# A change to a kernel

A Trainium2 kernel in Tile for eight cores. Each change is traced through the code before it is run; then its result is given, and at the end why.

## The inputs

From the reference program:

~~~python
D_MODEL = 2048
BATCH = 1
SEQ = 512
DEPTH = 1
D_MIX = D_MODEL
D_LRU = D_MIX // 2
D_RWKV = D_MIX - D_LRU
LRU_HEADS = 4
LRU_HEAD_DIM = D_LRU // LRU_HEADS
CONV_WIDTH = 4
LRU_C = 8.0
RWKV_HEAD_DIM = 64
RWKV_HEADS = D_RWKV // RWKV_HEAD_DIM
W_LORA = 64
A_LORA = 64
G_LORA = 160
RWKV_PROJ_W = 3 * D_RWKV + W_LORA + A_LORA + G_LORA
IN_W = 2 * D_LRU + RWKV_PROJ_W
D_FF = -(-8 * D_MODEL // (3 * 256)) * 256
N_MOD = 6
RMS_EPS = 1e-6
GN_EPS = 64e-5
L2_EPS = 1e-12
kernel_name = "hybrid_rglru_rwkv7_adaln_layer"
_IN_SPLITS = [D_LRU, 2 * D_LRU]
_RWKV_SPLITS = [int(s) for s in np.cumsum([D_RWKV, D_RWKV, D_RWKV, W_LORA, A_LORA])]
_first_inputs = setup_float32
~~~

The reference program's inputs, by name, type and shape, before any split over the cores:

~~~text
x: bfloat16 [1, 512, 2048]
c: bfloat16 [1, 2048]
w_ada: bfloat16 [1, 2048, 12288]
b_ada: bfloat16 [1, 12288]
norm_mix_g: bfloat16 [1, 2048]
w_in: bfloat16 [1, 2048, 5408]
conv_w: bfloat16 [1, 4, 1024]
conv_b: bfloat16 [1, 1024]
lru_wa: bfloat16 [1, 4, 256, 256]
lru_ba: bfloat16 [1, 1024]
lru_wx: bfloat16 [1, 4, 256, 256]
lru_bx: bfloat16 [1, 1024]
lru_lambda: bfloat16 [1, 1024]
rwkv_mu: bfloat16 [1, 3360]
rwkv_w0: bfloat16 [1, 1024]
rwkv_w2: bfloat16 [1, 64, 1024]
rwkv_a0: bfloat16 [1, 1024]
rwkv_a2: bfloat16 [1, 64, 1024]
rwkv_g2: bfloat16 [1, 160, 1024]
rwkv_k_k: bfloat16 [1, 1024]
rwkv_k_a: bfloat16 [1, 1024]
rwkv_r_k: bfloat16 [1, 16, 64]
rwkv_ln_g: bfloat16 [1, 1024]
rwkv_ln_b: bfloat16 [1, 1024]
w_out: bfloat16 [1, 2048, 2048]
norm_ffn_g: bfloat16 [1, 2048]
w_gu: bfloat16 [1, 2048, 11264]
w_down: bfloat16 [1, 5632, 2048]
final_norm_g: bfloat16 [2048]
~~~

## The kernel

This version passes the check below. Parts that the changes do not touch are left out, as marked.

~~~python
import concourse.bass as bass
from concourse import mybir
BF = mybir.dt.bfloat16
F32 = mybir.dt.float32
ACT = mybir.ActivationFunctionType
OP = mybir.AluOpType
AX = mybir.AxisListType
R8 = ("core_a", "core_b", "hbm")
GRP = [list(range(8))]
P = 128
T = 512
EXPM = -0.6065306597126334
K = 1024
def input_shard_spec():
    row = (None, R8)
    return {
        "norm_mix_g": row, "norm_ffn_g": row, "final_norm_g": (R8,),
        "conv_b": row, "lru_ba": row, "lru_bx": row, "lru_lambda": row,
        "rwkv_w0": row, "rwkv_a0": row, "rwkv_k_k": row, "rwkv_k_a": row,
        "rwkv_ln_g": row, "rwkv_ln_b": row,
        "conv_w": (None, None, R8), "rwkv_r_k": (None, R8, None),
        "rwkv_w2": (None, None, R8), "rwkv_a2": (None, None, R8), "rwkv_g2": (None, None, R8),
# ... lines 23 to 26 left out
def bc(ap, shape):
    return ap.broadcast_to(shape)
def kernel(tc, ins, outs):
    nc = tc.nc
    v, s, g, pe, sy = nc.vector, nc.scalar, nc.gpsimd, nc.tensor, nc.sync
# ... lines 32 to 36 left out
    ):
        EN = mybir.EngineType
# ... lines 39 to 41 left out
        def B(i, shape=None, dt=F32):
            cnt[0] += 1
            return psp.tile(shape or [P, 512], dt, name=f"b{i}_{cnt[0]}", offset=i * 2 * K)
        def L(shape, dt, name, off):
            return big.tile(shape, dt, name=name, offset=int(off * K))
# ... lines 47 to 53 left out
        wlo = L([P, 16, 288], BF, "wlo", 64.5)
# ... lines 55 to 59 left out
        ya = L([P, 8, T], BF, "ya", 94)
        yb = L([P, 8, T], BF, "yb", 102)
        u_all = L([P, 8, T], BF, "u_all", 110)
        wout = L([P, 16, 256], BF, "wout", 118)
        lo_all = L([P, 3, 8, 64], BF, "lo_all", 126)
        idf = cst.tile([P, P], F32, name="idf")
        idb = cst.tile([P, P], BF, name="idb")
        nidb = cst.tile([P, P], BF, name="nidb")
        bdb = cst.tile([P, P], BF, name="bdb")
        cent = cst.tile([P, P], BF, name="cent")
        bd64 = cst.tile([P, P], BF, name="bd64")
        onb = cst.tile([P, P], BF, name="onb")
        onf = cst.tile([P, P], F32, name="onf")
        mk2 = cst.tile([P, 2, P], BF, name="mk2")
        mkn = cst.tile([P, P], BF, name="mkn")
        v.memset(onf[:], 1.0)
        v.memset(onb[:], 1.0)
        g.affine_select(out=idf[:], in_=onf[:], pattern=[[1, P]], compare_op=OP.is_equal, fill=0.0, base=0, channel_multiplier=-1)
        for i, cmp in enumerate((OP.is_gt, OP.is_ge)):
            g.affine_select(out=mk2[:, i], in_=onb[:], pattern=[[1, P]], compare_op=cmp, fill=0.0, base=0, channel_multiplier=-1)
        g.affine_select(out=mkn[:], in_=onb[:], pattern=[[-1, P]], compare_op=OP.is_gt, fill=0.0, base=0, channel_multiplier=1)
        pid = nc.partition_id()
        DEP = mybir.DependencyInfo(mybir.DependencyClass.Sync, mybir.DependencyReason.DATA)
        iname = lambda i: getattr(i, "ins", i).name
        raw = lambda i: getattr(i, "ins", i)
        lds = []
        def ld(dst, src, after=(), depth=3):
            i = sy.dma_start(out=dst, in_=src)
            for a_ in after:
                tc.add_manual_dep(raw(i), iname(a_), DEP, reason="order")
            if len(lds) >= depth:
                tc.add_manual_dep(raw(i), iname(lds[-depth]), DEP, reason="throttle")
            lds.append(i)
            return i
        def ldt(dst, src, **kw):
            return sy.dma_start(out=dst, in_=src)
        tokt = cst.tile([1, 16], F32, name="tokt")
        ntok = [0]
        def token():
            i = g.memset(tokt[:, ntok[0]:ntok[0] + 1], 0.0)
            ntok[0] += 1
            return i
        cT = cst.tile([P, 16], BF, name="cT")
        sy.dma_start(out=cT[:], in_=ins["c"][0].rearrange("(p k) -> p k", k=16))
        nrow = cst.tile([4, P], BF, name="nrow")
        s.dma_start(out=nrow[0:2], in_=ins["norm_mix_g"][0].rearrange("(t p) -> t p", p=P))
        s.dma_start(out=nrow[2:4], in_=ins["norm_ffn_g"][0].rearrange("(t p) -> t p", p=P))
        sy.dma_start(out=xo[:], in_=ins["x"][0][ds(pid * 64, 64)])
        wada = ins["w_ada"][0].rearrange("(p k) (m c) -> p k m c", k=16, m=6)
        for m in range(2):
            sy.dma_start(out=wam[:, :, m], in_=wada[:, :, m, ds(pid * 256, 256)])
        brow = cst.tile([6, 256], BF, name="brow")
        sy.dma_start(out=brow[:], in_=ins["b_ada"][0].rearrange("(m c) -> m c", m=6)[:, ds(pid * 256, 256)])
        xin = ins["x"][0].rearrange("(a p) f -> p a f", p=P)
        row2 = cst.tile([14, P], BF, name="row2")
        mu_in = ins["rwkv_mu"]
        g.dma_start(out=row2[0:3], in_=mu_in[0, 0:3072].rearrange("(a x) -> a x", a=3)[:, ds(pid * P, P)])
        g.dma_start(out=row2[3:5], in_=mu_in[0, 3072:3328].rearrange("(a x) -> a x", a=2))
        g.dma_start(out=row2[5:6], in_=mu_in[0:1, 3232:3360])
        for i, n in enumerate(("rwkv_k_k", "rwkv_k_a", "rwkv_w0", "rwkv_a0")):
            g.dma_start(out=row2[6 + i:7 + i], in_=ins[n][0:1])
        g.dma_start(out=row2[10:14], in_=ins["conv_w"][0])
        win = ins["w_in"][0].rearrange("(k p) c -> p k c", p=P)
        def wload(w_, o_, after=(), n=2):
            e_ = 16 // n
            for q in range(n):
                ld(w_[:, q * e_:(q + 1) * e_], win[:, q * e_:(q + 1) * e_, ds(pid * P + o_, P)], after)
        w2p = cst.tile([P, P], BF, name="w2p")
        a2p = cst.tile([P, P], BF, name="a2p")
        g2a = cst.tile([P, P], BF, name="g2a")
        g2b = cst.tile([P, P], BF, name="g2b")
        row3 = cst.tile([7, P], BF, name="row3")
        wa_ = cst.tile([P, 2, P], BF, name="wa_")
        wx_ = cst.tile([P, 2, P], BF, name="wx_")
        xown = cst.tile([P, 4, 256], BF, name="xown")
        fgb = cst.tile([P, 256], BF, name="fgb")
        gfb = cst.tile([P, 256], BF, name="gfb_b")
# ... lines 137 to 146 left out
        mAK = cst.tile([P, 2, 64], BF, name="mAK")
        mAB = cst.tile([P, 2, 64], BF, name="mAB")
        mPN = cst.tile([P, 64], BF, name="mPN")
        id2 = cst.tile([P, 64], BF, name="id2")
        for a in range(2):
            h_ = slice(64 * a, 64 * a + 64)
            v.tensor_copy(mAK[h_], mk2[h_, :, h_])
            v.tensor_scalar(mAB[h_], mk2[h_, :, h_], -1.0, None, OP.mult)
# ... lines 155 to 157 left out
        gne = cst.tile([P, 1], F32, name="gne")
        rme = cst.tile([P, 1], F32, name="rme")
        v.memset(gne[:], 64e-5)
        v.memset(rme[:], 1e-6)
        nhf = cst.tile([P, 1], F32, name="nhf")
        v.memset(nhf[:], -0.5)
        gsa = cst.tile([P, 8, 2, 2], F32, name="gsa")
        shfa = cst.tile([P, 8, 2], BF, name="shfa")
        lo_s = cst.tile([P, 3, 64], BF, name="lo_s")
        cc1 = tc.collective(replica_groups=GRP, shared_outs=[xnA[:], gsa[:], lo_all[:], u_all[:]], sems=9)
        cc = cc1.__enter__()
        sem = list(cc.sems)
        def bcast(cx, dst, src, pat, sm):
            inc = cx.remote_dma_broadcast_einops(dst, src, remote_sem=sm, repeat=pat)
            cx.wait_inc(sm, inc, acquire=[dst])
        cs = cst.tile([P, 16], BF, name="cs")
        s.activation(cs[:], cT[:], ACT.Silu)
        s.preload_act_table_set("sigmoid_and_others")
        ssq = cst.tile([64, 2], F32, name="ssq")
        rsx = cst.tile([64, 1], F32, name="rsx")
# ... lines 178 to 186 left out
        v.tensor_copy(xs[:, 0:8], pxt[:, 0:8])
        s.copy(xs[:, 8:16], pxt[:, 8:16])
        xinc = [cc.remote_dma_broadcast_einops(xnA[:, :, 0:8], xs[:, 0:8], remote_sem=sem[5], repeat="R p k t -> S p R k t")]
        pr1 = B(6)
# ... lines 191 to 193 left out
        col1 = cst.tile([P, 16], F32, name="col1")
# ... lines 195 to 203 left out
        mod4 = cst.tile([P, 2, 2], F32, name="mod4")
        v.tensor_tensor(mod4[:], pa[:, 0:4].rearrange("p (m t) -> p m t", m=2), bada[:, 0:2], OP.add)
        gs = cst.tile([P, 2, 2], F32, name="gs")
        v.scalar_tensor_tensor(gs[:, 0], mod4[:, 1], 1.0, gmx, OP.add, OP.mult)
        v.tensor_copy(gs[:, 1], mod4[:, 0])
        ginc = cc.remote_dma_broadcast_einops(gsa[:], gs[:], remote_sem=sem[0], repeat="R p m t -> S p R m t")
        xinc.append(cc.remote_dma_broadcast_einops(xnA[:, :, 8:16], xs[:, 8:16], remote_sem=sem[8], repeat="R p k t -> S p R k t"))
        t0 = token()
        cc.wait_inc(sem[5], xinc[0], acquire=[xnA[:, :, 0:8]])
        cc.wait_inc(sem[0], ginc, acquire=[gsa[:]])
        cc.wait_inc(sem[8], xinc[1], acquire=[xnA[:, :, 8:16]])
        for q in range(2):
            ld(wlo[:, 8 * q:8 * q + 8], win[:, 8 * q:8 * q + 8, 5120:5408], (t0,))
        wload(wk, 3072)
        ldt(w2p[0:64], ins["rwkv_w2"][0])
        ldt(a2p[64:128], ins["rwkv_a2"][0], depth=4)
        for k in range(16):
            G_ = gsa[:, k // 2, 0, k % 2:k % 2 + 1]
            S_ = gsa[:, k // 2, 1, k % 2:k % 2 + 1]
            o_ = hT[:, k, 2:514].rearrange("p (r t) -> p r t", r=8)
            if k % 3 < 2:
                v.tensor_scalar(o_, xnA[:, :, k], G_, S_, OP.mult, OP.add)
            else:
                s.activation(o_, xnA[:, :, k], ACT.Identity, bias=S_, scale=G_)
        wa2 = L([P, 16, 4, 256], BF, "wa2", 0)
        rec_cm = tc.sbuf_pool(name="rec", bufs=1)
        rec = rec_cm.__enter__()
        def h1(n):
            return rec.tile([P, T], BF, tag="h1", bufs=10, name=n)
        def R_(shape, dt, n):
            return rec.tile(shape, dt, name=n)
        def l2(n):
            return rec.tile([P, T], F32, tag="l2", bufs=5, name=n)
        prf = cst.tile([P, 24], F32, name="prf")
# ... lines 238 to 240 left out
        omu = cst.tile([P, 6], F32, name="omu")
        v.tensor_scalar(omu[:], prf[:, 0:6], -1.0, 1.0, OP.mult, OP.add)
        ka1 = cst.tile([P, 1], F32, name="ka1")
        v.tensor_scalar(ka1[:], prf[:, 7:8], -1.0, 1.0, OP.mult, OP.add)
        def pc(i):
            return prf[:, i:i + 1]
        MU, KK, KA, W0, A0, CW, CB, BA, BX, LAM, LNG, LNB, RKP = 0, 6, 7, 8, 9, 10, 14, 15, 16, 17, 18, 19, 20
        def proj(w_, p_, ks):
            for k in ks:
                pe.matmul(p_[:], lhsT=w_[:, k], rhs=hT[:, k, 2:514], start=k == 0, stop=k == 15)
        def mix(src, i, out, tmp):
            s.activation(tmp[:], src[:], ACT.Identity, scale=omu[:, i:i + 1])
            v.tensor_copy(out[:, 0:1], tmp[:, 0:1])
            v.scalar_tensor_tensor(out[:, 1:T], src[:, 0:T - 1], pc(MU + i), tmp[:, 1:T], OP.mult, OP.add)
# ... lines 255 to 264 left out
        v.tensor_copy(hown[:], hT[:, :, ds(pid * 64 + 1, 65)])
        def warm(n, bank, rhs):
            pdm = B(bank)
            for _ in range(n):
                pe.matmul(pdm[:], lhsT=onb[:], rhs=rhs, start=True, stop=True)
# ... lines 270 to 272 left out
        for i, o_ in enumerate((0, 128, 160)):
# ... lines 274 to 287 left out
        fq = []
        def fill(n):
            for _ in range(n):
                if fq:
                    fq.pop(0)()
        def bg(w_, p_):
            for k in range(16):
                fq.append(lambda k=k: proj(w_, p_, (k,)))
# ... lines 296 to 350 left out
        def low(n):
            return tc.high_priority(offset=-n)
        vm = R_([P, T], BF, "vm")
        pv, pgt, pr = B(5), B(7), B(6)
# ... lines 355 to 365 left out
        hb = cst.tile([P, 2], F32, name="hb")
# ... lines 367 to 369 left out
        AK = R_([P, 2, 2, 4, 64], BF, "AK")
        def rot(n):
            return rec.tile([P, 2, 4, 64], BF, tag=n, bufs=2, name=n)
        def tsl(c):
            return slice(c * 64, c * 64 + 64)
# ... lines 375 to 378 left out
        PN, PT0 = rot("PN"), R_([P, 2, 4, 64], BF, "PT0")
        def pair(dst, w, lf, rf):
            for j in range(4):
                for a in range(2):
                    c = 2 * j + a
                    for h in range(2):
                        pe.matmul(dst[hsl[a], h, w * 256 + j * 64:w * 256 + j * 64 + 64], lhsT=lf(h, c), rhs=rf(h, c), start=True, stop=True)
# ... lines 386 to 395 left out
        def behind(i, j):
            tc.add_manual_dep(raw(i), iname(j), DEP, reason="order")
# ... lines 398 to 402 left out
        rkb = cst.tile([P, P], BF, name="rkb")
        g.tensor_scalar(rkb[:], bdb[:], pc(RKP), None, OP.mult)
        g.tensor_scalar(gl[:], gT[:], pc(LNG), 0.0, OP.mult, OP.add)
        def conv():
            behind(v.tensor_scalar(uf[:], plru[:], pc(CW + 3), pc(CB), OP.mult, OP.add), i_tt)
            for k in range(3):
                d = 3 - k
                v.scalar_tensor_tensor(uf[:, d:T], plru[:, 0:T - d], pc(CW + k), uf[:, d:T], OP.mult, OP.add)
# ... lines 411 to 413 left out
        RA = R_([P, 4, 2, 2, 64], BF, "RA")
        fill(6)
        pTT = B(2, [P, 512])
        pe.matmul(pTT[:], lhsT=idb[:], rhs=TTb[:].rearrange("p h j t -> p (h j t)"), start=True, stop=True, skip_group_check=True)
        PT = PT0
        for st in range(1, 6):
            pPn = B(4)
            pPt = B(3) if st < 5 else None
            for h in range(2):
                for j in range(4):
                    o_ = slice((h * 4 + j) * 64, (h * 4 + j) * 64 + 64)
                    for a in range(2):
                        pe.matmul(pPn[hsl[a], o_], lhsT=PT[hsl[a], h, j], rhs=PN[hsl[a], h, j], start=True, stop=True)
            if pPt is not None:
                for h in range(2):
                    for j in range(4):
                        o_ = slice((h * 4 + j) * 64, (h * 4 + j) * 64 + 64)
                        for a in range(2):
                            pe.matmul(pPt[hsl[a], o_], lhsT=PN[hsl[a], h, j], rhs=PT[hsl[a], h, j], start=True, stop=True)
            fill((5, 5, 6, 6, 5)[st - 1])
            nPN = rot("PN")
            v.tensor_copy(nPN[:].rearrange("p h j t -> p (h j t)"), pPn[:])
            PN = nPN
            if pPt is not None:
                nPT = rot("PT")
                s.copy(nPT[:].rearrange("p h j t -> p (h j t)"), pPt[:])
                PT = nPT
            for h in range(2):
                for j in range(4):
                    o_ = slice((h * 4 + j) * 64, (h * 4 + j) * 64 + 64)
                    for a in range(2):
                        pe.matmul(pTT[hsl[a], o_], lhsT=PN[hsl[a], h, j], rhs=TTb[hsl[a], h, j], start=False, stop=True,
                                  skip_group_check=True)
            if st == 5:
                mix(pr, 0, rm, mixB)
                v.tensor_tensor(ar[:, 1], c8(rm), E3p[:, :, 1:65], OP.mult)
                g.tensor_tensor(rk[:], rm[:], kp[:], OP.mult)
            TTb = rot("TTb")
            s.copy(TTb[:].rearrange("p h j t -> p (h j t)"), pTT[:])
            if st == 1:
                v.tensor_tensor(AK[:, 0], pp4(pAK0, 0), m4(mAK[:, 0]), OP.mult)
                pbt = B(1)
# ... lines 456 to 461 left out
                uinc = cc.remote_dma_broadcast_einops(u_all[:], ub[:], remote_sem=sem[2], repeat="R p t -> S p R t")
                tu_ = token()
            if st == 2:
                mix(pv, 2, vm, mixA)
                pbt = B(0)
                for j in range(4):
                    pe.matmul(pbt[:, j * P:(j + 1) * P], lhsT=bh[:, j * P:(j + 1) * P], rhs=nidb[:], start=True, stop=True)
                s.copy(btok[:].rearrange("p j x -> p (j x)"), pbt[:])
                lt = cst.tile([P, 8], F32, name="lt")
                v.tensor_scalar(lt[:, 0:1], pc(LAM), -1.0, pc(LAM), OP.mult, OP.max)
# ... lines 472 to 484 left out
                v.tensor_scalar(lt[:, 6:7], lt[:, 6:7], -4.0, None, OP.mult)
            if st == 3:
                pbt = B(1)
                for j in range(4):
                    pe.matmul(pbt[:, j * P:(j + 1) * P], lhsT=vm[:, j * P:(j + 1) * P], rhs=cent[:], start=True, stop=True)
                s.copy(vt[:].rearrange("p j x -> p (j x)"), pbt[:])
                pbt = B(0)
                for j in range(4):
                    pe.matmul(pbt[:, j * P:(j + 1) * P], lhsT=kh[:, j * P:(j + 1) * P], rhs=idb[:], start=True, stop=True)
                s.copy(ktok[:].rearrange("p j x -> p (j x)"), pbt[:])
            if st == 4:
                pak = B(0)
                for j in range(4):
                    for h in range(2):
                        o_ = slice((j * 2 + h) * 64, (j * 2 + h) * 64 + 64)
                        for a in range(2):
                            pe.matmul(pak[hsl[a], o_], lhsT=AK[hsl[a], 0, h, j], rhs=vt[hsl[a], j, h * 64:h * 64 + 64], start=True, stop=True)
                v.tensor_copy(RA[:, :, :, 1], pak[:].rearrange("p (j h x) -> p j h x", j=4, h=2))
        wo_in = ins["w_out"][0].rearrange("(k p) c -> p k c", p=P)
        ld(wout[:, 0:8], wo_in[:, 0:8], (tu_,))
        for m in range(3):
            for q in range(2):
                ld(wa2[:, 8 * q:8 * q + 8, m], wada[:, 8 * q:8 * q + 8, 2 + m, ds(pid * 256, 256)])
        ld(xown[:], xin[:, :, ds(pid * 256, 256)])
        ld(wout[:, 8:16], wo_in[:, 8:16])
        ldt(fgb[:], ins["final_norm_g"].rearrange("(o f) -> o f", o=1).broadcast_to([P, 256]), depth=4)
        ldt(gfb[:], ins["b_ada"][0:1, ds(pid * 256 + 5 * 2048, 256)].broadcast_to([P, 256]), depth=4)
        pP1 = B(5, [P, 2, 512])
        pair(pP1, 0, f_bh, f_rr)
        pair(pP1, 1, f_kh, f_rr)
        wguA = L([P, 16, 4, P], BF, "wguA", 32)
        guin = ins["w_gu"][0].rearrange("(k p) c -> p k c", p=P)
        def gload(dst, o_, n, after=(), depth=4):
            for q in range(2):
                src = guin[:, 8 * q:8 * q + 8, ds(pid * 704 + o_, n)]
                ld(dst[:, 8 * q:8 * q + 8], src if n <= P else src.rearrange("p k (m c) -> p k m c", c=P), after, depth)
        UP = 5632
        gload(wguA[:, :, 0:2], 0, 256, (), 3)
        pX = B(3, [P, 4, 2, 128])
        Xb = R_([P, 4, 2, 2, 64], BF, "Xb")
        for j in range(4):
            for h in range(2):
                for a in range(2):
                    pe.matmul(pX[hsl[a], j, h], lhsT=TTb[hsl[a], h, j], rhs=RA[hsl[a], j, h].rearrange("p w x -> p (w x)"),
                              start=True, stop=True)
        for gi in range(2):
            (s.copy if gi == 0 else v.tensor_copy)(
                Xb[:, 2 * gi:2 * gi + 2].rearrange("p j h w x -> p j h (w x)"), pX[:, 2 * gi:2 * gi + 2])
        v.tensor_tensor(AB1[:], pp4(pP1, 0), m4(mAB[:, 1]), OP.mult)
        v.tensor_tensor(AK[:, 1], pp4(pP1, 1), m4(mAK[:, 1]), OP.mult)
        s.preload_act_table_set("gelu_apprx_tanh_and_others")
        fill(5)
        pMN = B(0, [P, 2, 2, 4, 64])
        MT = R_([P, 4, 2, 64], BF, "MT")
        ND = R_([P, 4, 2, 64], F32, "ND")
        RT = R_([P, 4, 2, 64], BF, "RT")
        for j in range(4):
            for h in range(2):
                for a in range(2):
                    W_, XV = Xb[hsl[a], j, h, 0], Xb[hsl[a], j, h, 1]
                    bk, kk_ = btok[hsl[a], j, hsl[h]], ktok[hsl[a], j, hsl[h]]
                    vv = vt[hsl[a], j, hsl[h]]
                    pe.matmul(pMN[hsl[h], a, 0, j], lhsT=W_, rhs=bk, start=True, stop=True)
                    pe.matmul(pMN[hsl[h], a, 1, j], lhsT=bk, rhs=XV, start=True, stop=False)
                    pe.matmul(pMN[hsl[h], a, 1, j], lhsT=kk_, rhs=vv, start=False, stop=True)
        pRT = B(5, [P, 2, 512])
        for j in range(4):
# ... lines 552 to 554 left out
        cc.wait_inc(sem[2], uinc, acquire=[u_all[:]])
        up = R_([P, 2, T], BF, "up")
        v.tensor_copy(up[:], u_all[:, ds((pid // 2) * 2, 2)])
        pgr, pgi = B(4), B(3)
        for p_, w_ in ((pgr, wa_), (pgi, wx_)):
            for k in range(2):
                pe.matmul(p_[:], lhsT=w_[:, k], rhs=up[:, k], start=k == 0, stop=k == 1)
        ge = h1("ge")
        rg, ig, aa, m2 = l2("rg"), l2("ig"), l2("aa"), l2("m2")
        fill(6)
        e4 = eG[:].rearrange("p (j a) -> p a j", a=2)
        ja = lambda t_: t_[:].rearrange("p j a x -> p a j x")
        s.copy(ja(MT), pMN[:, :, 0])
        v.tensor_tensor(ja(RT), pRT[:, :, 0:256].rearrange("p a (j t) -> p a j t", j=4),
                        ar[:, 1].rearrange("p (j a) t -> p a j t", a=2), OP.add)
        v.tensor_tensor(ja(ND), pMN[:, :, 1], bc(e4.unsqueeze(3), [P, 2, 4, 64]), OP.mult)
        def lru1():
            s.activation(rg[:], pgr[:], ACT.Tanh, bias=hb[:, 0:1], scale=0.5)
            s.activation(ig[:], pgi[:], ACT.Tanh, bias=hb[:, 1:2], scale=0.5)
            s.activation(ge[:], pgt[:], ACT.Gelu_apprx_tanh)
            s.preload_act_table_set("natural_log_exp_and_others")
            s.activation(m2[:], rg[:], ACT.Exp, scale=lt[:, 7:8], bias=lt[:, 7:8])
            s.activation(aa[:], rg[:], ACT.Exp, scale=lt[:, 6:7], bias=lt[:, 6:7])
            g.tensor_scalar(ig[:], ig[:], 1.0, 0.5, OP.add, OP.mult)
            v.tensor_scalar(m2[:], m2[:], 1.0, -1e-38, OP.subtract, OP.min)
            g.tensor_tensor(ig[:], ig[:], uf[:], OP.mult)
            s.activation(m2[:], m2[:], ACT.Ln, scale=-1.0)
            s.activation(m2[:], m2[:], ACT.Exp, scale=0.5)
            v.memset(m2[:, 0:1], 1.0)
        ysq = h1("ysq")
        rs = R_([P, T], F32, "rs")
        t1 = R_([P, T], F32, "t1")
        ybo = R_([P, T], BF, "ybo")
        yao = R_([P, T], BF, "yao")
        bvg = R_([P, T], F32, "bvg")
        pY = B(0, [P, 2, 512])
        fsc = cst.tile([P, 1], F32, name="fsc")
        def ylocal(j):
            js = slice(j * 64, j * 64 + 64)
            for h in range(2):
                for a in range(2):
                    pe.matmul(pY[hsl[h], a, js], lhsT=vt[hsl[a], j, hsl[h]], rhs=AK[hsl[a], 1, h, j],
                              start=j == 0, stop=False, skip_group_check=True)
                    pe.matmul(pY[hsl[h], a, js], lhsT=Xb[hsl[a], j, h, 1], rhs=AB1[hsl[a], h, j],
                              start=False, stop=False, skip_group_check=True)
        NDc = ND[:].rearrange("p j a x -> p (j a) x")
        MTc = MT[:].rearrange("p j a x -> p (j a) x")
        RTc = RT[:].rearrange("p j a x -> p (j a) x")
        Sb = rec.tile([P, 64], BF, tag="Sb", bufs=8, name="Sb")
        v.tensor_copy(Sb[:], NDc[:, 0])
        DD = cst.tile([P, 8], F32, name="DD")
        v.tensor_tensor(DD[:, 0:7], eG[:, 0:7], eG[:, 1:8], OP.mult)
        def ft(n):
            return rec.tile([P, 64], F32, tag=n, bufs=2, name=n)
# ... lines 609 to 613 left out
        def ada(m, t):
            for k in range(16):
                pe.matmul(pm[:, m * 2 + t:m * 2 + t + 1], lhsT=wa2[:, k, m, t * P:(t + 1) * P], rhs=cs[:, k:k + 1],
                          start=k == 0, stop=k == 15)
        for c in range(1, 7):
            pS = pSs[:, 64 * c:64 * c + 64]
            ada((c - 1) // 2, (c - 1) % 2)
            if 2 <= c <= 5:
                ylocal(c - 2)
            for h in range(2):
                pe.matmul(pS[hsl[h], 0:64], lhsT=MTc[hsl[h], c], rhs=Sb[hsl[h]], start=True, stop=True)
            Sb = rec.tile([P, 64], BF, tag="Sb", bufs=8, name="Sb")
            Sbs.append(Sb)
# ... lines 627 to 630 left out
            if c < 6:
                qD = ft("qD")
                v.scalar_tensor_tensor(qD[:], pS[:, 0:64], DD[:, c:c + 1], ee[:], OP.mult, OP.add)
            if c == 1:
                lru1()
        assert not fq
        fence = v.tensor_copy(fsc[:], pY[:, 1, 255:256])
        for c in range(1, 8):
            for h in range(2):
                i_ = pe.matmul(pY[hsl[h], c % 2, c // 2 * 64:c // 2 * 64 + 64], lhsT=Sbs[c][hsl[h]], rhs=RTc[hsl[h], c], start=False,
                               stop=True, skip_group_check=True)
                behind(i_, fence)
        cc1.__exit__(None, None, None)
        z_all = L([P, 8, 2, 514], BF, "z_all", 48)
        ssg = cst.tile([8, T], F32, name="ssg")
        cz = tc.collective(replica_groups=GRP, shared_outs=[ya[:], yb[:], shfa[:], z_all[:, :, :, 2:514], ssg[:]], sems=10)
        cc = cz.__enter__()
        sem = list(cc.sems)
        sends = []
        def send(dst, src, pat="R p t -> S p R t"):
            sm = sem[len(sends)]
            sends.append((sm, cc.remote_dma_broadcast_einops(dst, src, remote_sem=sm, repeat=pat), dst))
        def recv(i):
            cc.wait_inc(sends[i][0], sends[i][1], acquire=[sends[i][2]])
        mod6 = cst.tile([P, 3, 2], F32, name="mod6")
        v.tensor_tensor(mod6[:], pm[:, 0:6].rearrange("p (m t) -> p m t", m=3), bada[:, 2:5], OP.add)
        shf = cst.tile([P, 2], BF, name="shf")
        v.tensor_copy(shf[:], mod6[:, 1])
        Gf = cst.tile([P, 2], F32, name="Gf")
        v.scalar_tensor_tensor(Gf[:], mod6[:, 2], 1.0, gfn, OP.add, OP.mult)
        hss = [slice(0, 256), slice(256, 512)]
        pbo = B(5)
        pe.matmul(pbo[:], lhsT=rkb[:], rhs=rk[:], start=True, stop=True)
        pvr = B(2)
        def gna(hf):
            hs = hss[hf]
            yv = pY[:, :, hf * 128:hf * 128 + 128].rearrange("p a (j t) -> p j a t", t=64)
            r4 = lambda t_: t_[:, hs].rearrange("p (j a t) -> p j a t", a=2, t=64)
            s.activation(r4(ysq), yv, ACT.Square)
            pe.matmul(pvr[:, hs], lhsT=bd64[:], rhs=ysq[:, hs], start=True, stop=True)
            s.activation(rs[:, hs], pvr[:, hs], ACT.Ln, bias=gne[:])
            s.activation(rs[:, hs], rs[:, hs], ACT.Exp, scale=-0.5)
            return yv, r4
        def gnb(hf, yv, r4):
            hs = hss[hf]
            v.tensor_tensor(r4(t1), yv, r4(gl), OP.mult)
            v.tensor_tensor(t1[:, hs], t1[:, hs], rs[:, hs], OP.mult)
            v.tensor_tensor(ybo[:, hs], t1[:, hs], bvg[:, hs], OP.add)
        def lru3(hf):
            hs = hss[hf]
            v.tensor_tensor(ig[:, hs], ig[:, hs], m2[:, hs], OP.mult)
            v.tensor_tensor_scan(rg[:, hs], aa[:, hs], ig[:, hs], rg[:, 255:256] if hf else 0.0, OP.mult, OP.add)
            return v.tensor_tensor(yao[:, hs], rg[:, hs], ge[:, hs], OP.mult)
        def bonus(hf, after):
            hs = hss[hf]
            behind(v.tensor_tensor(bvg[:, hs], pbo[:, hs], vm[:, hs], OP.mult), after)
            v.scalar_tensor_tensor(bvg[:, hs], bvg[:, hs], pc(LNB), gT[:, hs], OP.add, OP.mult)
        i_ya = lru3(0)
        y0 = gna(0)
        y1 = gna(1)
        bonus(0, i_ya)
        gnb(0, *y0)
        i_ya = lru3(1)
        bonus(1, i_ya)
        gnb(1, *y1)
        send(shfa[:], shf[:])
        for hf in range(2):
            send(ya[:, :, hss[hf]], yao[:, hss[hf]])
            send(yb[:, :, hss[hf]], ybo[:, hss[hf]])
        for i in range(5):
            recv(i)
        pxo = B(6, [P, 2, 512], BF)
        for t in range(2):
            for q in range(4):
                pe.transpose(pxo[:, t, q * P:(q + 1) * P], xown[:, q, t * P:(t + 1) * P], idb[:])
        xoT = rec.tile([P, 2, 512], BF, name="xoT")
        s.copy(xoT[:], pxo[:])
        warm(5, 4, vm[:])
        def gw(m, k):
            return wguA[:, k, m] if m < 4 else wguB[:, k, m - 4]
        x2T = L([P, 2, T], F32, "x2T", 110)
        zz = L([P, 2, T], BF, "zz", 114)
        sqz = L([P, 2, T], BF, "sqz", 116)
        rsb = L([P, T], F32, "rsb", 126)
        ssl = cst.tile([1, T], F32, name="ssl")
        po = [[B(4), B(7)], [B(3), B(5)]]
        v.tensor_copy(z_all[:, :, :, 1], shfa[:])
        for hf in range(2):
            hs = hss[hf]
            for t in range(2):
                for k in range(8):
                    pe.matmul(po[hf][t][:, 0:256], lhsT=wout[:, k, t * P:(t + 1) * P], rhs=ya[:, k, hs], start=k == 0, stop=False)
            for t in range(2):
                for k in range(8):
                    pe.matmul(po[hf][t][:, 0:256], lhsT=wout[:, 8 + k, t * P:(t + 1) * P], rhs=yb[:, k, hs], start=False, stop=k == 7)
                v.scalar_tensor_tensor(x2T[:, t, hs], po[hf][t][:, 0:256], mod6[:, 0, t:t + 1], xoT[:, t, hs], OP.mult, OP.add)
                s.activation(sqz[:, t, hs], x2T[:, t, hs], ACT.Square)
                v.tensor_scalar(zz[:, t, hs], x2T[:, t, hs], Gf[:, t:t + 1], None, OP.mult)
                if hf == 0:
                    send(z_all[:, :, t, 2:258], zz[:, t, hs])
            if hf == 0:
                zt = token()
            pss = B(6)
            for t in range(2):
                pe.matmul(pss[:, 0:256], lhsT=onb[:], rhs=sqz[:, t, hs], start=t == 0, stop=t == 1)
            s.copy(ssl[0:1, hs], pss[0:1, 0:256])
            if hf:
                send(z_all[:, :, :, 258:514], zz[:, :, hs], "R p t s -> S p R t s")
            send(ssg[0:8, hs], ssl[0:1, hs], "R p t -> S (R p) t")
        for i in range(5, 10):
            recv(i)
        cz.__exit__(None, None, None)
        wguB = L([P, 16, 7, P], BF, "wguB", 64.5)
        gload(wguA[:, :, 2:4], UP, 256, (zt,))
        gload(wguB[:, :, 0, 0:64], 640, 64)
        gload(wguB[:, :, 0, 64:128], UP + 640, 64)
        gload(wguB[:, :, 1:3], 256, 256)
        gload(wguB[:, :, 3:5], UP + 256, 256)
        gload(wguB[:, :, 5], 512, P)
        gload(wguB[:, :, 6], UP + 512, P)
        ld(wa2[:, :, 3], wada[:, :, 5, ds(pid * 256, 256)])
        wd = L([P, 8, 5, 256], BF, "wd", 0)
        wdh = L([P, 4, 256], BF, "wdh", 20)
        x2k = L([P, 4, 256], F32, "x2k", 22)
        wdin = ins["w_down"][0].rearrange("(r q) f -> r q f", r=8)
        wdp = wdin.rearrange("(a b) q f -> b q a f", b=2)
        for b in range(2):
            ld(wdh[64 * b:64 * b + 64], wdp[b, 640:704])
        for r in range(8):
            ld(wd[:, r], wdin[r, 0:640].rearrange("(i p) f -> p i f", p=P))
        rec_cm.__exit__(None, None, None)
        ffn_cm = tc.sbuf_pool(name="ffn", bufs=1)
        ffn = ffn_cm.__enter__()
        act_all = ffn.tile([P, 8, 5, T], BF, name="act_all")
        act_h = ffn.tile([P, 9, T], BF, name="act_h")
        ca = tc.collective(replica_groups=GRP, shared_outs=[act_all[:], act_h[:]], sems=2)
        cc = ca.__enter__()
        sem = list(cc.sems)
        shb = cst.tile([P, 11], F32, name="shb")
        banks = [(7, 4), (6, 2), (3, 5)]
        bi = [0]
        def ftile(dt, n, bufs=2):
            return ffn.tile([P, 256], dt, tag=n, bufs=bufs, name=n)
        def rstd(h2):
            hs2 = slice(h2 * 256, h2 * 256 + 256)
            prs = B(h2)
            pe.matmul(prs[:, 0:256], lhsT=onf[0:8], rhs=ssg[0:8, hs2], start=True, stop=True)
            s.preload_act_table_set("natural_log_exp_and_others")
            s.activation(rsb[:, hs2], prs[:, 0:256], ACT.Ln, scale=1.0 / 2048, bias=rme[:])
            s.activation(rsb[:, hs2], rsb[:, hs2], ACT.Exp, scale=-0.5)
        def gu(m, hf, bk):
            p_ = B(bk)
            r_ = slice(1, 258) if hf == 0 else slice(258, 514)
            n = 257 if hf == 0 else 256
            for n_, k in enumerate([*range(0, 16, 2), *range(1, 16, 2)]):
                pe.matmul(p_[:, 0:n], lhsT=gw(m, k), rhs=z_all[:, k // 2, k % 2, r_], start=n_ == 0, stop=n_ == 15)
            if hf == 0:
                s.copy(shb[:, m:m + 1], p_[:, 0:1])
                return p_[:, 1:257]
            return p_[:, 0:256]
        for hf in range(2):
            hs = slice(hf * 256, hf * 256 + 256)
            inc = 0
            for n_i, i in enumerate((1, 2, 0, 3, 4, 5)):
                bk = banks[bi[0] % 3]
                bi[0] += 1
                n = 64 if i == 0 else P
                if i == 0:
                    pgx = gu(4, hf, bk[0])
                    gp_, up_ = pgx[0:64], pgx[64:128]
                    gb, ub_ = shb[0:64, 4:5], shb[64:128, 4:5]
                else:
                    mg, mu_ = ((0, 2), (1, 3), (5, 7), (6, 8), (9, 10))[i - 1]
                    pg_, pu_ = gu(mg, hf, bk[0]), gu(mu_, hf, bk[1])
                    gp_, up_ = pg_, pu_
                    gb, ub_ = shb[:, mg:mg + 1], shb[:, mu_:mu_ + 1]
                if hf == 0 and n_i == 0:
                    rstd(0)
                if hf == 0 and n_i == 4:
                    rstd(1)
                if hf == 1 and i == 2:
# ... lines 812 to 814 left out
                    gfc = cst.tile([P, 256], F32, name="gfc")
# ... lines 816 to 822 left out
                if i == 0:
# ... lines 824 to 827 left out
                    for b in range(2):
                        inc += cc.remote_dma_broadcast_einops(act_h[64 * b:64 * b + 64, 1 - b:9 - b, hs], ac[0:64],
                                                              remote_sem=sem[hf], repeat="R p t -> S p R t")
                else:
                    v.tensor_tensor(tu[:], up_, rsb[:, hs], OP.mult)
                    v.scalar_tensor_tensor(ac[:], tu[:], ub_, sg[:], OP.add, OP.mult)
# ... lines 834 to 837 left out
        for t in range(2):
            px2 = B(t)
            for q in range(4):
                pe.transpose(px2[:, q * P:(q + 1) * P], x2T[:, t, q * P:(q + 1) * P], idf[:])
            s.copy(x2k[:, :, t * P:(t + 1) * P], px2[:].rearrange("p (q f) -> p q f", q=4))
        x3_all = L([P, 4, 8, 129], F32, "x3_all", 32)
        ots = [L([P, 8, 256], BF, f"ot{q}", 64.5 + 4 * q) for q in range(4)]
        cf = tc.collective(replica_groups=GRP, shared_outs=[x3_all[:]], sems=4)
        cc = cf.__enter__()
        sem = list(cc.sems)
        oin = outs[0][0].rearrange("(q p) f -> p q f", p=P)
        s.preload_act_table_set("natural_log_exp_and_others")
        ms.__exit__(None, None, None)
        ms = tc.manual_schedule(engines={EN.Activation, EN.SP, EN.Pool, EN.PE, EN.DVE})
        ms.__enter__()
        tinc = []
        def finish(q):
            cc.wait_inc(sem[q], tinc[q], acquire=[x3_all[:, q]])
            sr = ffn.tile([P, 1], F32, tag="sr", bufs=2, name="sr")
# ... lines 857 to 867 left out
        for q in range(4):
# ... lines 869 to 877 left out
            x3 = ffn.tile([P, 256], F32, tag="x3", bufs=2, name="x3")
            v.tensor_tensor(x3[:], pd[:, 0:256], gfc[:], OP.mult)
            v.tensor_tensor(x3[:], x3[:], x2k[:, q], OP.add)
            pay = ffn.tile([P, 129], F32, tag="pay", bufs=2, name="pay")
            jk = ffn.tile([P, 256], BF, tag="jk", bufs=2, name="jk")
# ... lines 883 to 892 left out
~~~

## The check

Each version is built for the chip and then run in the instruction-level simulator with its race detector on. The run must end, and the outputs must be finite and agree with the reference within bounds. A version can fail by a data race, a semaphore race, a deadlock, NaN or inf, wrong values, a read of memory that it has not written, or a refusal by the build. The simulator fills memory that was never written with NaN and refuses most reads of bytes that still belong to an earlier tile. Tile gives a tile its slot at its first write; tiles of one tag take their slots in the order in which the code first writes them, while other ready work may be reordered; a deadlock over slots is found when the kernel is built.

## Change 1, to the kernel above

~~~diff
--- before.py
+++ after.py
@@ -108,6 +108,8 @@
         wada = ins["w_ada"][0].rearrange("(p k) (m c) -> p k m c", k=16, m=6)
         for m in range(2):
             sy.dma_start(out=wam[:, :, m], in_=wada[:, :, m, ds(pid * 256, 256)])
+        win = ins["w_in"][0].rearrange("(k p) c -> p k c", p=P)
+        sy.dma_start(out=wlo[:, 0:4], in_=win[:, 0:4, 5120:5408])
         brow = cst.tile([6, 256], BF, name="brow")
         sy.dma_start(out=brow[:], in_=ins["b_ada"][0].rearrange("(m c) -> m c", m=6)[:, ds(pid * 256, 256)])
         xin = ins["x"][0].rearrange("(a p) f -> p a f", p=P)
@@ -212,8 +214,8 @@
         cc.wait_inc(sem[5], xinc[0], acquire=[xnA[:, :, 0:8]])
         cc.wait_inc(sem[0], ginc, acquire=[gsa[:]])
         cc.wait_inc(sem[8], xinc[1], acquire=[xnA[:, :, 8:16]])
-        for q in range(2):
-            ld(wlo[:, 8 * q:8 * q + 8], win[:, 8 * q:8 * q + 8, 5120:5408], (t0,))
+        for a_, b_ in ((4, 10), (10, 16)):
+            ld(wlo[:, a_:b_], win[:, a_:b_, 5120:5408], (t0,))
         wload(wk, 3072)
         ldt(w2p[0:64], ins["rwkv_w2"][0])
         ldt(a2p[64:128], ins["rwkv_a2"][0], depth=4)
@@ -430,7 +432,7 @@
                         o_ = slice((h * 4 + j) * 64, (h * 4 + j) * 64 + 64)
                         for a in range(2):
                             pe.matmul(pPt[hsl[a], o_], lhsT=PN[hsl[a], h, j], rhs=PT[hsl[a], h, j], start=True, stop=True)
-            fill((5, 5, 6, 6, 5)[st - 1])
+            fill((5, 5, 6, 6, 2)[st - 1])
             nPN = rot("PN")
             v.tensor_copy(nPN[:].rearrange("p h j t -> p (h j t)"), pPn[:])
             PN = nPN
@@ -514,12 +516,13 @@
         pair(pP1, 1, f_kh, f_rr)
         wguA = L([P, 16, 4, P], BF, "wguA", 32)
         guin = ins["w_gu"][0].rearrange("(k p) c -> p k c", p=P)
-        def gload(dst, o_, n, after=(), depth=4):
-            for q in range(2):
+        def gload(dst, o_, n, after=(), depth=4, qs=range(2)):
+            for q in qs:
                 src = guin[:, 8 * q:8 * q + 8, ds(pid * 704 + o_, n)]
                 ld(dst[:, 8 * q:8 * q + 8], src if n <= P else src.rearrange("p k (m c) -> p k m c", c=P), after, depth)
         UP = 5632
         gload(wguA[:, :, 0:2], 0, 256, (), 3)
+        gload(wguA[:, :, 2:4], UP, 256, (), 3, (0,))
         pX = B(3, [P, 4, 2, 128])
         Xb = R_([P, 4, 2, 2, 64], BF, "Xb")
         for j in range(4):
@@ -533,7 +536,7 @@
         v.tensor_tensor(AB1[:], pp4(pP1, 0), m4(mAB[:, 1]), OP.mult)
         v.tensor_tensor(AK[:, 1], pp4(pP1, 1), m4(mAK[:, 1]), OP.mult)
         s.preload_act_table_set("gelu_apprx_tanh_and_others")
-        fill(5)
+        fill(3)
         pMN = B(0, [P, 2, 2, 4, 64])
         MT = R_([P, 4, 2, 64], BF, "MT")
         ND = R_([P, 4, 2, 64], F32, "ND")
@@ -561,7 +564,7 @@
                 pe.matmul(p_[:], lhsT=w_[:, k], rhs=up[:, k], start=k == 0, stop=k == 1)
         ge = h1("ge")
         rg, ig, aa, m2 = l2("rg"), l2("ig"), l2("aa"), l2("m2")
-        fill(6)
+        fill(2)
         e4 = eG[:].rearrange("p (j a) -> p a j", a=2)
         ja = lambda t_: t_[:].rearrange("p j a x -> p a j x")
         s.copy(ja(MT), pMN[:, :, 0])
@@ -571,7 +574,6 @@
         def lru1():
             s.activation(rg[:], pgr[:], ACT.Tanh, bias=hb[:, 0:1], scale=0.5)
             s.activation(ig[:], pgi[:], ACT.Tanh, bias=hb[:, 1:2], scale=0.5)
-            s.activation(ge[:], pgt[:], ACT.Gelu_apprx_tanh)
             s.preload_act_table_set("natural_log_exp_and_others")
             s.activation(m2[:], rg[:], ACT.Exp, scale=lt[:, 7:8], bias=lt[:, 7:8])
             s.activation(aa[:], rg[:], ACT.Exp, scale=lt[:, 6:7], bias=lt[:, 6:7])
@@ -581,6 +583,7 @@
             s.activation(m2[:], m2[:], ACT.Ln, scale=-1.0)
             s.activation(m2[:], m2[:], ACT.Exp, scale=0.5)
             v.memset(m2[:, 0:1], 1.0)
+            s.preload_act_table_set("gelu_apprx_tanh_and_others")
         ysq = h1("ysq")
         rs = R_([P, T], F32, "rs")
         t1 = R_([P, T], F32, "t1")
@@ -617,6 +620,7 @@
                           start=k == 0, stop=k == 15)
         for c in range(1, 7):
             pS = pSs[:, 64 * c:64 * c + 64]
+            fill((0, 2, 2, 2, 2, 1, 0)[c])
             ada((c - 1) // 2, (c - 1) % 2)
             if 2 <= c <= 5:
                 ylocal(c - 2)
@@ -634,6 +638,8 @@
             if c == 1:
                 lru1()
         assert not fq
+        s.activation(ge[:], pgt[:], ACT.Gelu_apprx_tanh)
+        s.preload_act_table_set("natural_log_exp_and_others")
         fence = v.tensor_copy(fsc[:], pY[:, 1, 255:256])
         for c in range(1, 8):
             for h in range(2):
@@ -668,9 +674,11 @@
             r4 = lambda t_: t_[:, hs].rearrange("p (j a t) -> p j a t", a=2, t=64)
             s.activation(r4(ysq), yv, ACT.Square)
             pe.matmul(pvr[:, hs], lhsT=bd64[:], rhs=ysq[:, hs], start=True, stop=True)
+            return yv, r4
+        def gnr(hf):
+            hs = hss[hf]
             s.activation(rs[:, hs], pvr[:, hs], ACT.Ln, bias=gne[:])
             s.activation(rs[:, hs], rs[:, hs], ACT.Exp, scale=-0.5)
-            return yv, r4
         def gnb(hf, yv, r4):
             hs = hss[hf]
             v.tensor_tensor(r4(t1), yv, r4(gl), OP.mult)
@@ -688,6 +696,8 @@
         i_ya = lru3(0)
         y0 = gna(0)
         y1 = gna(1)
+        gnr(0)
+        gnr(1)
         bonus(0, i_ya)
         gnb(0, *y0)
         i_ya = lru3(1)
@@ -705,7 +715,7 @@
                 pe.transpose(pxo[:, t, q * P:(q + 1) * P], xown[:, q, t * P:(t + 1) * P], idb[:])
         xoT = rec.tile([P, 2, 512], BF, name="xoT")
         s.copy(xoT[:], pxo[:])
-        warm(5, 4, vm[:])
+        warm(4, 4, vm[:])
         def gw(m, k):
             return wguA[:, k, m] if m < 4 else wguB[:, k, m - 4]
         x2T = L([P, 2, T], F32, "x2T", 110)
@@ -715,11 +725,23 @@
         ssl = cst.tile([1, T], F32, name="ssl")
         po = [[B(4), B(7)], [B(3), B(5)]]
         v.tensor_copy(z_all[:, :, :, 1], shfa[:])
-        for hf in range(2):
-            hs = hss[hf]
+        shb = cst.tile([P, 11], F32, name="shb")
+        def gu(m, hf, bk):
+            p_ = B(bk)
+            r_ = slice(1, 258) if hf == 0 else slice(258, 514)
+            n = 257 if hf == 0 else 256
+            for n_, k in enumerate([*range(0, 16, 2), *range(1, 16, 2)]):
+                pe.matmul(p_[:, 0:n], lhsT=gw(m, k), rhs=z_all[:, k // 2, k % 2, r_], start=n_ == 0, stop=n_ == 15)
+            if hf == 0:
+                s.copy(shb[:, m:m + 1], p_[:, 0:1])
+                return p_[:, 1:257]
+            return p_[:, 0:256]
+        def pya(hf):
             for t in range(2):
                 for k in range(8):
-                    pe.matmul(po[hf][t][:, 0:256], lhsT=wout[:, k, t * P:(t + 1) * P], rhs=ya[:, k, hs], start=k == 0, stop=False)
+                    pe.matmul(po[hf][t][:, 0:256], lhsT=wout[:, k, t * P:(t + 1) * P], rhs=ya[:, k, hss[hf]], start=k == 0, stop=False)
+        def pyb(hf):
+            hs = hss[hf]
             for t in range(2):
                 for k in range(8):
                     pe.matmul(po[hf][t][:, 0:256], lhsT=wout[:, 8 + k, t * P:(t + 1) * P], rhs=yb[:, k, hs], start=False, stop=k == 7)
@@ -728,20 +750,27 @@
                 v.tensor_scalar(zz[:, t, hs], x2T[:, t, hs], Gf[:, t:t + 1], None, OP.mult)
                 if hf == 0:
                     send(z_all[:, :, t, 2:258], zz[:, t, hs])
-            if hf == 0:
-                zt = token()
+        def ssum(hf):
+            hs = hss[hf]
             pss = B(6)
             for t in range(2):
                 pe.matmul(pss[:, 0:256], lhsT=onb[:], rhs=sqz[:, t, hs], start=t == 0, stop=t == 1)
             s.copy(ssl[0:1, hs], pss[0:1, 0:256])
-            if hf:
-                send(z_all[:, :, :, 258:514], zz[:, :, hs], "R p t s -> S p R t s")
             send(ssg[0:8, hs], ssl[0:1, hs], "R p t -> S (R p) t")
+        pya(0)
+        pyb(0)
+        zt = token()
+        pya(1)
+        ssum(0)
+        pyb(1)
+        send(z_all[:, :, :, 258:514], zz[:, :, hss[1]], "R p t s -> S p R t s")
+        gu_first = gu(0, 0, 7)
+        ssum(1)
         for i in range(5, 10):
             recv(i)
         cz.__exit__(None, None, None)
         wguB = L([P, 16, 7, P], BF, "wguB", 64.5)
-        gload(wguA[:, :, 2:4], UP, 256, (zt,))
+        gload(wguA[:, :, 2:4], UP, 256, (zt,), 4, (1,))
         gload(wguB[:, :, 0, 0:64], 640, 64)
         gload(wguB[:, :, 0, 64:128], UP + 640, 64)
         gload(wguB[:, :, 1:3], 256, 256)
@@ -766,7 +795,6 @@
         ca = tc.collective(replica_groups=GRP, shared_outs=[act_all[:], act_h[:]], sems=2)
         cc = ca.__enter__()
         sem = list(cc.sems)
-        shb = cst.tile([P, 11], F32, name="shb")
         banks = [(7, 4), (6, 2), (3, 5)]
         bi = [0]
         def ftile(dt, n, bufs=2):
@@ -778,16 +806,6 @@
             s.preload_act_table_set("natural_log_exp_and_others")
             s.activation(rsb[:, hs2], prs[:, 0:256], ACT.Ln, scale=1.0 / 2048, bias=rme[:])
             s.activation(rsb[:, hs2], rsb[:, hs2], ACT.Exp, scale=-0.5)
-        def gu(m, hf, bk):
-            p_ = B(bk)
-            r_ = slice(1, 258) if hf == 0 else slice(258, 514)
-            n = 257 if hf == 0 else 256
-            for n_, k in enumerate([*range(0, 16, 2), *range(1, 16, 2)]):
-                pe.matmul(p_[:, 0:n], lhsT=gw(m, k), rhs=z_all[:, k // 2, k % 2, r_], start=n_ == 0, stop=n_ == 15)
-            if hf == 0:
-                s.copy(shb[:, m:m + 1], p_[:, 0:1])
-                return p_[:, 1:257]
-            return p_[:, 0:256]
         for hf in range(2):
             hs = slice(hf * 256, hf * 256 + 256)
             inc = 0
@@ -801,7 +819,8 @@
                     gb, ub_ = shb[0:64, 4:5], shb[64:128, 4:5]
                 else:
                     mg, mu_ = ((0, 2), (1, 3), (5, 7), (6, 8), (9, 10))[i - 1]
-                    pg_, pu_ = gu(mg, hf, bk[0]), gu(mu_, hf, bk[1])
+                    pg_ = gu_first if (hf, n_i) == (0, 0) else gu(mg, hf, bk[0])
+                    pu_ = gu(mu_, hf, bk[1])
                     gp_, up_ = pg_, pu_
                     gb, ub_ = shb[:, mg:mg + 1], shb[:, mu_:mu_ + 1]
                 if hf == 0 and n_i == 0:
~~~

### Trace

**1. Hunks in order.**
- `win` moves up. `wlo[:, 0:4]` is loaded early on SP, and the later pair covers 4:10 and 10:16.
- The fill counts at st 5, before `pMN` and after the gate matmuls shrink, and a fill is added in the `c` loop.
- `gload` gains `qs`. Half of `wguA[:, :, 2:4]` is loaded early, the other half after `zt`.
- The Gelu of `pgt` (bank 7) moves from `lru1` to after the loop, with table preloads.
- `gna` is split into `gna` and `gnr`; `warm` goes from 5 to 4.
- `shb` and `gu` move up. The output projection becomes `pya`, `pyb` and `ssum`, reordered.
- `gu_first = gu(0, 0, 7)` is placed before the receive loop, and the ffn loop reuses it.

**2. Early `wlo`.** Is any k slice missed or loaded twice? 0:4, 4:10 and 10:16 cover 16 slices once each. `wlo` is 16·288·2 = 9216 bytes at 64.5 KiB, so 64.5 to 73.5. Its only earlier neighbours are in lines 47 to 59, partly left out. The later definition of `win` remains and is the same view.

**3. Fill total.** `assert not fq` requires every queued closure to be popped. Before, the altered and printed calls gave 6 + 27 + 5 + 6 = 44. Now st gives 5+5+6+6+2 = 24, with 6, 3 and 2 beside it, and the loop tuple at indices 1 to 6 gives 2+2+2+2+1+0 = 9. That makes 44, so the assertion holds as before.

**4. Does a late fill cross a load that the loop needs?** In trip c = 1, PE runs `fill(2)`, then `ada(0, 0)`, which reads `wa2` at 0 to 32 KiB. Fills continue to c = 5 and read `hT` and a projection weight. If either shared bytes with `wa2`, the load would wait for a fill behind `ada`. The offsets of `hT` and the weights are left out, so nothing printed shows such an overlap. The point stays open and carries no weight.

**5. Gelu move.** Does anyone read `ge` before it is written? Its reader is `lru3`, `v.tensor_tensor(yao[:, hs], rg[:, hs], ge[:, hs], OP.mult)`, called after the collective exit. The Gelu is written after `assert not fq`, so all of `pgt`'s matmuls precede it in the code. The next printed holder of bank 7 is `po[0][1]`, created later. `lru1` ends by preloading the gelu set, and the natural-log set is loaded after the Gelu, before `gnr`'s Ln and Exp. This closes.

**6. `gna` and `gnr`.** Both variance matmuls write halves of `pvr` in bank 2, then ScalarE reads it in `gnr(0)` and `gnr(1)`. `gnb` runs after both and reads `rs`. Tile orders the PE writes and ACT reads of that tile, so the writer comes first for every half.

**7. `wguA`.** For m = 0 and 1 both q are loaded by the first call. For m = 2 and 3, q = 0 is loaded early and q = 1 after `zt`, with `(zt,), 4, (1,)`. `gu(0, ...)` uses only m = 0, `wguA[:, k, 0]`, so its weights are complete. The first `gu(2, ...)` follows the late half. `zt` is now assigned after `pyb(0)`, before its use. The weights close.

**8. PSUM of the new order.** `po` holds banks 4, 7, 3 and 5, and `pss` holds 6. `pya(1)` writes 3 and 5 while `ssum(0)` uses 6. `gu_first` takes `B(7)`, whose previous tile `po[0][1]` is last read by the `scalar_tensor_tensor` of `pyb(0)`, t = 1. Tile orders that release. In the ffn loop the first trip has `bk = (7, 4)`, so `gu_first` stands in the bank it would have had and `pu_` goes to 4. Nothing else takes bank 7 before `gu_first` is consumed. `shb` column 0 is written by the `s.copy` inside `gu`, under the moved tile. The banks hold up.

**9. Send indices.** `send` numbers by `len(sends)`: `shf` is 0, `ya` and `yb` are 1 to 4. `pyb(0)` sends z t = 0 as 5 and t = 1 as 6. `ssum(0)` is 7, the second-half z is 8, `ssum(1)` is 9. Ten semaphores were requested, and each is waited once through its own entry, so the counts match.

**10. What does `gu_first` read, and which wait covers it?** With `hf` 0, `r_ = slice(1, 258)` and n = 257. The first trip k = 0 reads `z_all[:, 0, 0, 1:258]`; k = 8 reads `z_all[:, 4, 0, 1:258]`; the last, k = 15, reads `z_all[:, 7, 1, 1:258]`. Column 1 comes from the local `v.tensor_copy(z_all[:, :, :, 1], shfa[:])`, after `recv(0)`. Columns 2 to 257 of rank slots 0 to 7 are filled by `send(z_all[:, :, t, 2:258], zz[:, t, hs])` on all eight cores, entries 5 and 6.

The only waits on those are `for i in range(5, 10): recv(i)`, which stand after `gu_first` and `ssum(1)`. Before the change, `gu` was called only after that loop and `cz.__exit__`.

**11. Could anything else order them?** The last wait before the matmuls is `recv(4)`. It covers `yb`'s second half and says nothing about a peer's z. The local core's own sends precede `gu_first` in the code, but issuing a send is not arrival of seven peers' writes. The Trainium skill's DMA page says that only the full completion count on the semaphore shows data has landed. The interposed `pya(1)`, `ssum(0)` and `pyb(1)` give PE time, but no edge. The acquire at `recv(5)` comes later in the code, so Tile can at most make it follow the read, which is the wrong direction. The read of columns 2 to 257 is therefore unordered with remote writes into the same SBUF bytes.

**12. How would it appear?** If peers are late, the matmul reads bytes of `z_all` not yet filled, giving unwritten data or NaN. If they are early, values may be right. Either way there is a PE read and seven cores' remote writes with no synchronisation between them.

**13. Weighing.** The fill count, weights, banks and send numbering hold. The missing wait before `gu(0, 0, 7)` is present on every schedule. The unordered pair is certain, while a read of unwritten bytes depends on arrival time and ranks second. The possible loop cycle of step 4 rests on unseen offsets. The forecast is a data race on `z_all`.

Verdict before the run: it fails with a data race (chance of passing: 5 in 100).

### Result

The version failed with a data race.

~~~text
concourse.bass_interp.WorkerRaceCondition: Worker process crashed during simulation: 1 (exit code 1), 2 (exit code 1), 4 (exit code 1), 5 (exit code 1)
Worker 1 raised bass_rust.RaceCondition: Multi-core race on z_all_1386: prior op issued by core 0, current op issued by core 0 (detected on core 0)
READ(z_all_1386) without proper synchronization with prior op WRITE(z_all_1386) that updates collective_5_88 to 18, but this READ only waited on collective_5_88 >= 16.
Prior Instruction I-1487 :  PL RemoteDMABroadcastHostgenTriggerAnt wait:S[DVE_88]>=150 out=[dt.bfloat16@z_all_1386_set+2:[[8224, 128], [1028, 8], [1, 256]]] in=[dt.bfloat16@zz_1450_set:[[1024, 128], [1, 256]]] contiguous_bytes=512 remote_sem=106 remote_sem_name=collective_5_88 local_sem_update=SyncUpdate(sync_type='semaphore', id=127, ant_name='DMAHOSTGEN0_88', update_mode='sem-add-imm', update_value=16, update_reg=None) src_stride_d=0 src_stride_i=262144 src_stride_j=0 dst_stride_s=2056 dst_stride_i=262144 dst_stride_j=0 dim_i=128 dim_j=1 dst_shared=False cce=0 cce_dtype=0 replica_group_size= [cut]
Current Instruction I-1546 :  PE Matmult wait:S[DMAHOSTGEN0_88]>=64 out=[dt.float32@b7_52_1545_set:[[512, 128], [1, 257]]] in=[dt.bfloat16@z_all_1386_set+1:[[8224, 128], [1, 257]], dt.bfloat16@wguA_1042_set:[[8192, 128], [1, 128]]] start_tensor_calc=True stop_tensor_calc=False tile_size=(128, 128) tile_position=(0, 0) ldweights=False  layer=timed_kernel
Prior Instruction Traceback:
File "kernel.py", line 761, in kernel
pyb(0)
File "kernel.py", line 752, in pyb
send(z_all[:, :, t, 2:258], zz[:, t, hs])
File "kernel.py", line 658, in send
sends.append((sm, cc.remote_dma_broadcast_einops(dst, src, remote_sem=sm, repeat=pat), dst))
~~~

## Trying a fix

Steps 10 and 11 found it. Matmult I-1546 of `gu(0, 0, 7)` reads `z_all`, beginning at column 1, with `collective_5_88` covered only to 16; send I-1487 from `pyb(0)` raises it to 18. A repair must declare entries 5 and 6 before that call, since later k read both t halves.

~~~diff
--- before.py
+++ after.py
@@ -765,7 +765,9 @@
         pyb(1)
         send(z_all[:, :, :, 258:514], zz[:, :, hss[1]], "R p t s -> S p R t s")
+        recv(5)
+        recv(6)
         gu_first = gu(0, 0, 7)
         ssum(1)
-        for i in range(5, 10):
+        for i in range(7, 10):
             recv(i)
         cz.__exit__(None, None, None)
~~~

With both counts declared first, the matmuls wait for columns 2 to 257 of both halves; column 1 is local and 258 onward is not read. Each of the ten entries is still waited once. `gu_first` now holds PE until every peer has sent entries 5 and 6, which precede each peer's own `gu_first`, so no cycle arises. A remaining risk is a second fault in the later banks or loads, which the stopped run never reached; the printed lines show none. Chance of passing: 90 in 100.

The patched version passed the check.

The run confirms that the two declarations ahead of `gu_first` close the reported race and that no second fault shows in the check; the patched version was not run on a chip. The patch cures the fault. `gu_first` still stands ahead of `ssum(1)` and of the `recv` calls for entries 7 to 9, so no part of the change is given up. By the printed code the two calls could also stand right after `pyb(0)`, which makes both sends; that placement was not run.

## Why change 1 failed

The meaning of `cc.wait_inc`, settled from the tools' source, decides it: by default the call executes nothing and holds no engine. It makes this core's later accesses of its `acquire=` buffers wait for the count, so one written after the read binds nothing in it. In the base kernel all of `gu` came after `for i in range(5, 10):`, which protected every read.

A chip could be harmed too: the matmuls read peers' slots with no wait for their data. This was not run.

The trace in hindsight. The forecast was right, and by the right cause. Steps 10 and 11 decided it.

Step 12 is false in "seven cores' remote writes": eight cores push into `z_all`, and the reported pair is core 0's own push against core 0's read. Step 11 is false in "The last wait before the matmuls is `recv(4)`": `recv` executes nothing, and I-1546 itself waits on `S[DMAHOSTGEN0_88]>=64`.

The fill counts, 44 on both sides, recount correctly.

Step 4 rested on left-out offsets. The patched version keeps those fills and passes, so that doubt is settled for the check. Step 13's second fault, unwritten bytes, has the same cause and does not show in the patched version.

To carry over. When a consumer of a remotely filled buffer is moved earlier, list the columns it reads and the sends that fill them. Check that each such send's `wait_inc` with `acquire=` stands before the consumer in the code, since a later one does not hold it.
